# A change to a kernel

A Trainium2 kernel in Tile. Each change is traced through the code before it is run; then its result is given, and at the end why.

## The inputs

From the reference program:

~~~python
D_MODEL = 1024
BATCH = 1
SEQ = 1024
DEPTH = 2
CHUNK = 64
N_A_LAYERS = DEPTH // 2
N_B_LAYERS = DEPTH - N_A_LAYERS
GMLP_BLOCK = 128
GMLP_WIDTH = D_MODEL
GMLP_GROUPS = 8
GMLP_GROUP_DIM = GMLP_WIDTH // GMLP_GROUPS
N_HEADS = 16
HEAD_DIM = D_MODEL // N_HEADS
LEFT_CHUNKS = 8
BAND = (LEFT_CHUNKS + 1) * CHUNK
PAD = LEFT_CHUNKS * CHUNK
REL_CLIP = 128
REL_SIZE = 2 * REL_CLIP + 1
D_FF = ((8 * D_MODEL // 3 + 127) // 128) * 128
CONV_WIDTH = 3
EPS = 1e-6
NEG_INF = -1e30
kernel_name = "hybrid_gmlp_chunkattn_yoco_convffn"
_drawn_inputs = setup_inputs
def setup_inputs(seed: int = 0) -> dict:
    key = jax.random.key(seed)
    ks = jax.random.split(key, 20)
    nrm = lambda k, shape, s: jax.random.normal(k, shape, jnp.float32) * s
    gain = lambda k, shape: 1.0 + nrm(k, shape, 0.02)
    HD = N_HEADS * HEAD_DIM
    return {
        "x": nrm(ks[0], (BATCH, SEQ, D_MODEL), 1.0),
        "a_norm_g": gain(ks[1], (N_A_LAYERS, D_MODEL)),
        "a_w_in": nrm(ks[2], (N_A_LAYERS, D_MODEL, 2 * GMLP_WIDTH), D_MODEL ** -0.5),
        "a_v_norm_g": gain(ks[3], (N_A_LAYERS, GMLP_WIDTH)),
        "a_w_s": nrm(ks[4], (N_A_LAYERS, GMLP_GROUPS, GMLP_BLOCK, GMLP_BLOCK), GMLP_BLOCK ** -0.5),
        "a_b_s": 1.0 + nrm(ks[5], (N_A_LAYERS, GMLP_GROUPS, GMLP_BLOCK), 0.01),
        "a_w_out": nrm(ks[6], (N_A_LAYERS, GMLP_WIDTH, D_MODEL), GMLP_WIDTH ** -0.5),
        "kv_norm_g": gain(ks[7], (D_MODEL,)),
        "w_kv": nrm(ks[8], (D_MODEL, 2 * HD), D_MODEL ** -0.5),
        "b_norm_g": gain(ks[9], (N_B_LAYERS, D_MODEL)),
        "b_w_q": nrm(ks[10], (N_B_LAYERS, D_MODEL, HD), D_MODEL ** -0.5),
        "b_rel_bias": nrm(ks[11], (N_B_LAYERS, N_HEADS, REL_SIZE), 0.5),
        "b_w_o": nrm(ks[12], (N_B_LAYERS, HD, D_MODEL), HD ** -0.5),
        "f_norm_g": gain(ks[13], (DEPTH, D_MODEL)),
        "f_w_in": nrm(ks[14], (DEPTH, D_MODEL, 2 * D_FF), D_MODEL ** -0.5),
        "f_conv_w": nrm(ks[15], (DEPTH, CONV_WIDTH, 2 * D_FF), CONV_WIDTH ** -0.5),
        "f_conv_b": nrm(ks[16], (DEPTH, 2 * D_FF), 0.01),
        "f_w_down": nrm(ks[17], (DEPTH, D_FF, D_MODEL), D_FF ** -0.5),
        "final_norm_g": gain(ks[18], (D_MODEL,)),
    }
def setup_inputs(seed=0):
    import zlib
    import numpy as np
    out = dict(_drawn_inputs(seed))
    spreads = {}
    factors = {'a_norm_g': 2.825,
     'a_v_norm_g': 6.2,
     'a_b_s': 8.0,
     'kv_norm_g': 8.0,
     'b_norm_g': 8.0,
     'f_norm_g': 3.267,
     'f_conv_b': 6.822,
     'final_norm_g': 8.412,
     'b_rel_bias': 3.492}
    for name, (base, spread) in spreads.items():
        noise = np.random.default_rng([zlib.crc32(name.encode()), seed]).standard_normal(out[name].shape)
        drawn = base * np.exp(spread * noise) if base else spread * noise
        out[name] = __import__('jax').numpy.asarray(drawn.astype(out[name].dtype))
    for name, factor in factors.items():
        out[name] = (out[name] * factor).astype(out[name].dtype)
    return out
~~~

## The kernel

This version passes the check below. Parts that the changes do not touch are left out, as marked.

~~~python
from contextlib import ExitStack
from itertools import chain, cycle
import numpy as np
import concourse.bass as bass
import concourse.tile as tile
from concourse import mybir
from concourse._compat import with_exitstack
F32 = mybir.dt.float32
F32R = mybir.dt.float32r
AF = mybir.ActivationFunctionType
ALU = mybir.AluOpType
AX = mybir.AxisListType
PSUM = bass.MemoryType.PSUM
DRAM = bass.MemoryType.DRAM
P = 128
T = 1024
D = 1024
H = 512
KD = D // P
NB = T // P
FF = 2816
# ... lines 22 to 29 stand in the diff
C_CW = 48
C_CB = C_CW + 2 * 3 * 2 * NF
C_B256 = C_CB + 2 * 2 * NF
C_N = C_B256 + NH
def f32(ap):
    return ap.bitcast(F32)
@with_exitstack
def trunk(ctx: ExitStack, tc: tile.TileContext, x, a_win, a_wv, a_wst, a_bs, a_wout, w_kv, w_q, w_o,
          f_win, f_wdown, bias, cst, consts, fgain, out):
    nc = tc.nc
    V, S, G = nc.vector, nc.scalar, nc.gpsimd
    ctx.enter_context(tc.manual_schedule(engines={mybir.EngineType.PE}))
    clock, pending, inside = [0.0], [], [False]
    behind = {}
    def tick(n=H):
        clock[0] += max(n / 2400, 0.107) + 0.0025
        if inside[0]:
            return
        inside[0] = True
        while pending and pending[0][0] <= clock[0]:
            pending.pop(0)[2]()
        inside[0] = False
    def put_off(us, fn):
        pending.append((clock[0] + us, len(pending), fn))
        pending.sort(key=lambda e: e[0])
    def catch_up():
        while pending:
            pending.pop(0)[2]()
    cp = ctx.enter_context(tc.tile_pool(name="cp", bufs=1))
    yp = ctx.enter_context(tc.tile_pool(name="yp", bufs=16))
    wp = ctx.enter_context(tc.tile_pool(name="wp", bufs=4))
    dp = ctx.enter_context(tc.tile_pool(name="dp", bufs=1, space=DRAM))
    psum = {}
    def open_psum(n, bufs, small=4):
        psum["ctx"], psum["n"] = ExitStack(), n
        psum["a"] = psum["ctx"].enter_context(tc.tile_pool(name="pj", bufs=bufs, space=PSUM, reuse_waits="tile"))
        open_small(small)
    def open_small(bufs=4):
        psum["s"] = psum["ctx"].enter_context(tc.tile_pool(name="sm", bufs=bufs, space=PSUM, reuse_waits="tile"))
    raws = {}
    def open_raw(bufs):
        raws["ctx"] = ExitStack()
        raws["p"] = raws["ctx"].enter_context(tc.tile_pool(name="wr", bufs=bufs, reuse_waits="tile"))
    def new_raw(shape, name="raw"):
        return raws["p"].tile(shape, F32, tag="raw", name=name)
    def open_places():
        psum["ctx"], psum["turn"] = ExitStack(), ExitStack()
        psum["up"], psum["gate"] = [None] * 2, [None] * 2
        for i, ctx, side in ((0, "ctx", "right"), (1, "turn", "left")):
            pool = psum[ctx].enter_context(tc.tile_pool(name=f"pl{i}", bufs=1, space=PSUM, side=side, reuse_waits="tile"))
# ... lines 80 to 82 left out
    def close_psum():
        psum["ctx"].close()
    def psA(name):
        return psum["a"].tile([P, psum["n"]], F32, tag="ps", name=name)
    def psS(name):
        if "banks" in psum:
            return next(psum["banks"])
        return psum["s"].tile([P, H], F32, tag="ps", name=name)
    cc = cp.tile([P, C_N], F32, name="cc")
    ident = cp.tile([P, P], F32, name="ident")
# ... lines 93 to 100 left out
    def col(c):
        return cc[:, c:c + 1]
    def split(hi, lo, src, eng=V):
        behind[S] = S.copy(hi, src)
        return eng.tensor_tensor(lo, src, f32(hi), op=ALU.subtract)
    class Halves:
        def __init__(self, tiles):
            self.tiles = [t.rearrange("p (k c) -> p k c", c=P) for t in tiles]
        def __getitem__(self, i):
# ... lines 110 to 117 stand in the diff
                G.tensor_tensor(raw, raw, cc[:, gain:gain + KD].unsqueeze(2).broadcast_to([P, KD, P]), op=ALU.mult)
        if pool:
            w = tuple(pool.tile([P, T], F32R, tag=n, name=n).rearrange("p (k c) -> p k c", c=P) for n in ("whi", "wlo"))
# ... lines 121 to 126 left out
    def proj(ps, w, xs):
        for _ in products(ps, w, xs, range(KD), KD - 1):
            pass
    def products(ps, w, xs, ks, last):
        wh, wl = w
# ... lines 132 to 145 left out
    halves = [slice(0, H), slice(H, T)]
# ... lines 147 to 150 left out
        behind[G] = G.tensor_tensor(r[:, :n], v[:, :n], mhalf[:, :n], op=ALU.pow)
        return r
    def spread(r, pool, eng=None):
        bc = psS("bc")
# ... lines 155 to 170 left out
    def square_sum(acc, h, m, pool, cs=slice(0, H), apart=False, eng=(2,)):
        if m < 2:
            acc.append(pool.tile([P, H], F32, tag="acc", name="acc", bufs=accs[0]))
# ... lines 174 to 182 left out
        (G if m in eng else V).tensor_tensor(a, a, sq, op=ALU.add)
        if m == KD - 2 and not (apart and cs.start):
            V.tensor_tensor(a, a, acc[1][:, cs], op=ALU.add)
    def rstd_rows(acc, pool, then, cs=slice(0, H)):
        pt = psS("pm")
        sums = [acc[0][:, cs], *([acc[1][:, cs]] if len(acc) > 2 and cs.start else []), *acc[2:]]
        n = (cs.stop - cs.start) // P
        for k, a in enumerate(sums):
            for i in range(n):
                nc.tensor.matmul(pt[:, i:i + 1], a[:, i * P:(i + 1) * P], ones[:, 0:1], start=k == i == 0,
                                 stop=k == len(sums) - 1, skip_group_check=True)
                tick(0)
# ... lines 195 to 211 stand in the diff
        def __getitem__(self, i):
            t = i[1].start // H
            return self.parts[t][i[0], i[1].start - t * H:i[1].stop - t * H]
# ... lines 215 to 228 stand in the diff
    def new_x():
# ... lines 230 to 241 stand in the diff
                put_off(0.9 * k, lambda k=k: tile_k(k))
        put_off(waits[0], lambda: rstd_rows(acc, npl, lambda r: put_off(waits[1], lambda: scale(r))))
    def norm_second(h, acc, gain, X, wait=3.6):
        def scale(r):
            bc = spread(r, npl, S)
            def ys_of(k):
                return [[h[i][:, hs] for hs in halves] for i in (k, k + 4)]
            def part(n, k, new, y, eng=V):
                X[n][k] = b = new()
                split(*b, y, eng)
            def row(work, parts):
                for k, fn in enumerate(work):
                    fn(k)
# ... lines 255 to 263 stand in the diff
            def t2(k):
                (y11, y12), (y21, y22) = ys_of(k)
                V.tensor_tensor(y12, y22, y12, op=ALU.subtract)
# ... lines 267 to 273 stand in the diff
            late.extend(lambda k=k: part("T3", k, new_t, ys_of(k)[0][1]) for k in range(4))
            late.extend(lambda k=k: part("T4", k, new_t, ys_of(k)[1][0]) for k in range(4))
        put_off(wait, lambda: rstd_rows(acc, npl, lambda r: put_off(3.2, lambda: scale(r))))
    def product(ps, w, xs, first):
        wh, wl = (a.rearrange("p (k c) -> p k c", c=P) for a in w)
        for k in range(4):
            while xs[k] is None:
                pending.pop(0)[2]()
            nc.tensor.matmul(ps, wh[:, k, :], xs[k][0], start=first and k == 0, stop=False, skip_group_check=True)
            tick()
            nc.tensor.matmul(ps, wl[:, k, :], xs[k][0], start=False, stop=False, skip_group_check=True)
            tick()
        for k in range(4):
            nc.tensor.matmul(ps, wh[:, k, :], xs[k][1], start=False, stop=k == 3, skip_group_check=True)
            tick()
# ... lines 289 to 296 left out
    h_ctx = ExitStack()
    hp = h_ctx.enter_context(tc.tile_pool(name="hp", bufs=1, side="right", reuse_waits="tile"))
    npool_ctx = ExitStack()
    npl = npool_ctx.enter_context(tc.tile_pool(name="npl", bufs=3, side="right", reuse_waits="tile"))
    h_all, h = new_h(hp)
    hsave = [dp.tile([KD, P, T], F32, name=f"hsave{i}") for i in range(3)]
# ... lines 303 to 307 left out
    X = new_x()
    accs[0] = 3
    a_ctx, v_ctx, u_ctx = ExitStack(), ExitStack(), ExitStack()
    a1 = a_ctx.enter_context(tc.tile_pool(name="a1", bufs=1, reuse_waits="tile"))
    a2 = a_ctx.enter_context(tc.tile_pool(name="a2", bufs=2, reuse_waits="tile"))
    cw = v_ctx.enter_context(tc.tile_pool(name="cw", bufs=7, reuse_waits="tile"))
    a8 = v_ctx.enter_context(tc.tile_pool(name="a8", bufs=8, reuse_waits="tile"))
    ax = v_ctx.enter_context(tc.tile_pool(name="ax", bufs=2, reuse_waits="tile"))
    ws = a1.tile([P, KD, 2 * P], F32R, name="ws")
    bsb = a1.tile([P, KD, P], F32, name="bsb")
    ys = [[None] * KD, [None] * KD]
# ... lines 319 to 328 left out
        def load(self, j):
            t = self.t
            for i in range(4):
                self.xs[i][j] = a8.tile([P, H], F32, tag="x", name="xt")
                behind["x"] = nc.sync.dma_start(self.xs[i][j], x[t * H + i * P:t * H + (i + 1) * P, halves[j]])
# ... lines 334 to 361 left out
        def spread(self):
            rb[self.t] = a2.tile([P, H], F32, tag="rb", name="rb")
            S.copy(rb[self.t], spread(rs[self.t], npl))
# ... lines 365 to 369 left out
        def norm(self):
            V.tensor_reduce(self.vms, self.vst, axis=AX.X, op=ALU.add)
            vr[self.t] = rstd_of(self.vms, 4, npl)
# ... lines 373 to 375 left out
        def load(self, k, raw=None):
            raw = new_raw([P, 2, H]) if raw is None else raw
            nc.sync.dma_start(raw, a_wv[k * P:(k + 2) * P, self.cs].rearrange("(j p) c -> p j c", p=P))
            self.raw[k], self.raw[k + 1] = raw[:, 0, :], raw[:, 1, :]
        def split(self, k, lo=V):
            self.w[k] = new_w() if k == KD - 1 else tuple(cw.tile([P, H], F32R, tag=n, name=n) for n in ("ch", "cl"))
            split(*self.w[k], self.raw[k], lo)
    def by_tile(ps, t, n, c, ks=range(KD)):
        ns = slice(n * P, (n + 1) * P)
# ... lines 385 to 390 left out
        for _ in range(n):
# ... lines 392 to 400 left out
    pss = [[psA("vps") for _ in range(4)], None]
    todo = []
# ... lines 403 to 423 left out
        pss[1] = [(psS if n < 2 else psA)("vps") for n in range(4)]
# ... lines 425 to 466 left out
    a3 = u_ctx.enter_context(tc.tile_pool(name="a3", bufs=2, reuse_waits="tile"))
# ... lines 468 to 471 left out
        vh, vl = (a3.tile([P, H], F32R, tag=n, name=n) for n in ("vh", "vl"))
# ... lines 473 to 491 left out
        rows = [a3.tile([P, T], F32, tag="sr", name="sr") for _ in range(2)]
        for i in range(2):
            nc.sync.dma_start(rows[i], a_wout[m + 4 * i].rearrange("p k c -> p (k c)"))
        A = {f"A{n + 1}{k + 1}": rows[n][:, halves[k]] for n in range(2) for k in range(2)}
# ... lines 496 to 523 left out
    def out_a(after):
        psum["ctx"], psum["turn"] = ExitStack(), ExitStack()
        bank = {}
        for b, ctx, side in (("b", "ctx", "right"), ("a", "turn", "left")):
            pool = psum[ctx].enter_context(tc.tile_pool(name=f"po{b}", bufs=1, space=PSUM, side=side, reuse_waits="tile"))
            bank[b] = [pool.tile([P, H], F32, tag=f"o{i}", name="ops") for i in range(4)]
        with tc.tile_pool(name="dxa", bufs=4, reuse_waits="tile") as dx, \
                tc.tile_pool(name="dua", bufs=2, side="right", reuse_waits="tile") as du:
# ... lines 532 to 535 left out
            places = cycle([new_raw] * 4 + [lambda shape: dx.tile(shape, F32, tag="raw", name="raw")] * 4)
# ... lines 537 to 570 left out
                    s1[m] = du.tile([P, H], F32, tag="s1", name="s1", bufs=4)
# ... lines 572 to 609 left out
    def ffn(l, X):
        gs = {n: dp.tile([P, NP, H], F32, name=f"g{n}{l}") for n in RIGHT.values()}
        ds = {f"S{i}": dp.tile([P, NP, H], F32, name=f"dS{i}{l}") for i in range(1, 5)}
# ... lines 613 to 615 left out
        left = ExitStack()
        tpool["p"] = left.enter_context(tc.tile_pool(name=f"tp{l}", bufs=12, reuse_waits="tile"))
        f = {"a": left.enter_context(tc.tile_pool(name=f"fa{l}", bufs=4, reuse_waits="tile"))}
# ... lines 619 to 621 left out
        def open_right():
            catch_up()
            npool_ctx.close()
            f["S"] = right.enter_context(tc.tile_pool(name=f"fS{l}", bufs=4, side="right", reuse_waits="tile"))
# ... lines 626 to 634 left out
        blocks, ready, due, whole = {}, [], [], []
        state = [{"ps": [psum[n][j % 2] for n in ("up", "gate")], "a": [None, None]} for j in range(NF)]
        def load(j):
            raw = [new_raw([P, KD, P]) for _ in range(2)]
            for i in range(2):
                behind["load"] = nc.sync.dma_start(raw[i], f_win[l, i * NF + j])
            flat = [r.rearrange("p k c -> p (k c)") for r in raw]
            blocks[j] = {f"A{i + 1}{k + 1}": flat[i][:, halves[k]] for i in range(2) for k in range(2)}
# ... lines 643 to 654 left out
            src = block_sum(blocks[j], p if x else LEFT[p], lambda: f["S"].tile([P, H], F32, tag="S", name="S"), V)
# ... lines 656 to 693 left out
        for n, (j, p, x) in enumerate(steps):
# ... lines 695 to 734 left out
                behind["turn"] = V.tensor_tensor(g2, g2, st["s5"], op=ALU.add)
            elif p == 4:
                conv(j, 1)
                whole.append(j)
        gated(whole.pop())
# ... lines 740 to 746 stand in the diff
            entry.enter_context(tc.manual_schedule(
                engines={mybir.EngineType.Activation, mybir.EngineType.DVE, mybir.EngineType.SP}))
            steps = [(p, q) for p in (1, 6, 2, 7, 5, 4, 3) for q in range(NP)]
            ready, raw, sets = [], {}, [0]
            end = 4 if l else 1
            def load(p, q):
                n = min(2, NP - q)
                g, d = (dx.tile([P, 2, H], F32, tag="raw", name="raw") if (sets[0] % 4 >= 2) != (sets[0] >= 20) else new_raw([P, 2, H])
                        for _ in range(2))
                sets[0] += 1
                src = {1: wd[:, q:q + n, 0, halves[0]], 2: wd[:, q:q + n, 1, halves[0]],
# ... lines 758 to 763 left out
            def make():
# ... lines 765 to 778 left out
            order = {V: behind["turn"]}
            s1, acc = [None] * 4, [[], []]
            def whole(p, m, ps, cs=slice(0, H), sums=None):
                (h11, h12), (h21, h22) = ([h[i][:, hs] for hs in halves] for i in (m, m + 4))
                if p == 1:
                    s1[m] = du.tile([P, H], F32, tag="s1", name="s1", bufs=4)
                    S.copy(s1[m], ps)
                    return
                if p in (6, 7):
                    u = du.tile([P, H], F32, tag="u", name="u")
                    V.tensor_tensor(u, ps, s1[m], op=ALU.add)
                    for x in ((h12,) if p == 6 else (h21, h22)):
                        G.tensor_tensor(x, x, u, op=ALU.add)
                    return
# ... lines 793 to 798 stand in the diff
            for n, (p, q) in enumerate(steps):
                while len(ready) < min(n + 4, len(steps)):
                    make()
                if n in range(8, 24, 2):
                    k = n // 2 - 4
                    for hs in halves:
# ... lines 805 to 810 stand in the diff
                def tiles(m, todo, cs=slice(0, H)):
                    ps, ms = bank[b][m], slice(m * P, (m + 1) * P)
                    for k in todo:
# ... lines 814 to 834 left out
                if p == 4:
                    del psum["banks"]
                    psum["turn"].close()
                    open_small()
# ... lines 839 to 845 stand in the diff
        hp = h_ctx.enter_context(tc.tile_pool(name="hb", bufs=1, side="right", reuse_waits="tile"))
        h_all, h = new_h(hp)
        open_n(l)
    def open_n(l):
# ... lines 850 to 868 stand in the diff
    QE, QS, KM, KS = ([b0.tile([P, T], F32R, name=f"{n}0")] for n in ("qe", "qs", "km", "ks"))
    def constant_rows(c, places):
        oth = rows[c][1]
        for tl, off in ((QE[c], P), (KM[c], P + T)):
            for hs in halves:
                e = places()
# ... lines 875 to 945 stand in the diff
        return psum["a"].tile([P, H], F32, tag="po", name=name)
    def psP(name):
        return psum["a"].tile([P, H], F32, tag="pr", name=name)
    def load_o(k, t, pool=None):
        os_[t][k] = oh, ol = tuple(pool.tile([P, H], F32R, tag=n, name=n, bufs=KD) for n in ("oh", "ol")) if pool else new_y()
# ... lines 951 to 953 left out
    with tc.tile_pool(name="b1", bufs=1, reuse_waits="tile") as b1, \
            tc.tile_pool(name="b2", bufs=2, reuse_waits="tile") as b2, \
            tc.tile_pool(name="b3", bufs=3, reuse_waits="tile") as b3:
# ... lines 957 to 988 stand in the diff
                self.bt = b2.tile([P, 512], F32, tag="bias", name="bias")
                behind["bias"] = nc.sync.dma_start(self.bt, bias[hd])
                self.ma = b2.tile([P, NB], F32, tag="ma", name="ma")
                self.mb = b2.tile([P, NB], F32, tag="mb", name="mb")
            def block(self, b):
                c, bt, ma, mb = self.c, self.bt, self.ma, self.mb
# ... lines 995 to 1010 left out
            def row(self):
                row = 64 if self.c == 0 else 0
                ps = psS("mr")
                nc.tensor.transpose(ps[0:NB, 0:P], self.mb, ident)
                tick(0)
                mr = b2.tile([NB, P], F32R, tag="mr", name="mr")
                S.copy(mr, ps[0:NB, 0:P])
                behind["row"] = nc.sync.dma_start(f32(QE[self.c][row:row + 1, :]), f32(mr))
        marks = [None] * 3
        class Head:
# ... lines 1021 to 1024 left out
            def score(self, kb):
                c, bt = self.c, self.bt
# ... lines 1027 to 1033 left out
                def product(a, b):
                    ps = psS("st")[:, :b - a]
                    cols = slice(q0 + a, q0 + b)
                    nc.tensor.matmul(ps, KM[c][:, ks], QE[c][:, cols], start=True, stop=False)
                    tick(b - a)
                    nc.tensor.matmul(ps, KS[c][:, ks], QS[c][:, cols], start=False, stop=True)
                    tick(b - a)
                    return ps
                near = product(0, n if nq <= 4 else n2)
                marks[0] = V.tensor_tensor(pf[:, :n2], near[:, :n2], bt[:, :n2], op=ALU.add)
                S.activation(pf[:, :n2], pf[:, :n2], AF.Exp)
# ... lines 1045 to 1052 stand in the diff
            def value(self, kb):
                c, (ph, pl) = self.c, self.p.pop(kb)
                q0 = kb * P
# ... lines 1056 to 1072 left out
        class Pair:
# ... lines 1074 to 1076 left out
            def done(self, c, t, po):
                own, oth = rows[c]
# ... lines 1079 to 1106 left out
                def turned():
                    with tc.issue_after(marks[0].ins):
                        V.reciprocal(few, few)
                    s, r = dens[p][t]
                    nc.sync.dma_start(r.rearrange("c (p a) -> p c a", a=4), few.rearrange("p (c a) -> p c a", c=2))
                    for i in range(2):
                        nc.sync.dma_start(den[rows[i][0]], r[i].partition_broadcast(64))
                    put_off(waits[1], scale)
                def scale():
                    with tc.issue_after(marks[0].ins):
                        V.tensor_tensor(o, o, den, op=ALU.mult)
                    if stays:
                        os_[t][p] = new_y()
                        split(*os_[t][p], o)
                        return
                    split(oh, ol, o)
                    put_off(2.5 if p < LAST - 1 else 0, store)
                def store():
                    nc.sync.dma_start(osave[0, p, :, halves[t]], f32(oh))
                    nc.sync.dma_start(osave[1, p, :, halves[t]], f32(ol))
                if p == LAST:
# ... lines 1128 to 1152 stand in the diff
                ps = bank("wo")
                yield from products(ps, w, os_[0], range(LAST), None)
# ... lines 1155 to 1161 stand in the diff
            if i == 0:
                if c == 0:
# ... lines 1164 to 1176 stand in the diff
                    todo = [(m, lambda m=m: ws.pop(m), psP if m < 2 else psS) for m in range(6)]
                    fill = chain(fill, output(todo[:3]))
                if s - LAST * 2 * NB in loads:
                    m = loads.index(s - LAST * 2 * NB)
                    with ExitStack() as after:
                        for ins in marks:
                            after.enter_context(tc.issue_after(ins.ins))
                        ws[m] = load_w(w_o[m]) if m < 2 else load_w(w_o[m], new=new_y)
            if s == NH * NB - 6:
                for i2 in range(4):
                    place = f32(bt.tile([P, T], F32R, tag=("thi", "tlo")[i2 % 2], name="hr"))
                    for j in range(2):
                        hr.append(place[:, halves[j]])
                        with tc.issue_after(behind["row"].ins):
                            nc.sync.dma_start(hr[-1], hsave[1][2 * i2 + j, :, halves[0]])
            head.score(i)
            waiting.append((head, i))
# ... lines 1194 to 1211 stand in the diff
            for _ in range(n - n // 2):
                next(fill, None)
            if mx:
                for b in end.get(i, ()):
                    mx.block(b)
        for _ in fill:
            pass
        fill = output(todo[3:])
# ... lines 1220 to 1223 left out
        for _ in fill:
# ... lines 1225 to 1228 left out
    X = new_x()
    with tc.tile_pool(name="wo", bufs=2, reuse_waits="tile") as wop:
# ... lines 1231 to 1233 left out
        for t in range(2):
            acc = []
# ... lines 1236 to 1257 left out
        ps = psS("fin")
# ... lines 1259 to 1266 left out
        return yp.tile([P, H], F32, tag="yh", name="o")
    gained = []
    def final(n, acc, cs=slice(0, H)):
        if not fg:
            for j in range(2):
                fg.append(yp.tile([P, H], F32, tag="yl", name="fg"))
                nc.scalar.dma_start(fg[j], fgain[halves[j]].partition_broadcast(P))
        i0, blocks = cs.start // P, range(cs.start // P, cs.stop // P)
# ... lines 1275 to 1283 left out
        def scaled(r):
            for i in blocks:
                S.mul(gained[i], gained[i], r[:, i - i0:i - i0 + 1])
                store(1, i, 1, gained[i], nc.scalar if i0 else nc.sync)
                put_off(4.0, lambda i=i: rows(r, i, 0))
# ... lines 1289 to 1295 left out
    gs, ds = ffn(1, X)
# ... lines 1297 to 1347 left out
def kernel(**inputs):
# ... lines 1349 to 1352 left out
    for name, a in arrays_of(inputs).items():
        a = np.ascontiguousarray(a)
        arrays[f"in_{name}"] = a
        args.append(nc.dram_tensor(f"in_{name}", a.shape, mybir.dt.from_np(a.dtype), kind="ExternalInput").ap())
    args.append(nc.dram_tensor("out_0", (T, D), F32, kind="ExternalOutput").ap())
# ... lines 1358 to 1361 left out
~~~

## The check

Each version is built for the chip and then run in the instruction-level simulator with its race detector on. The run must end, and the outputs must be finite and agree with the reference within bounds. A version can fail by a data race, a semaphore race, a deadlock, NaN or inf, wrong values, a read of memory that it has not written, or a refusal by the build. The simulator fills memory that was never written with NaN and refuses most reads of bytes that still belong to an earlier tile. Tile gives a tile its slot at its first write; tiles of one tag take their slots in the order in which the code first writes them, while other ready work may be reordered; a deadlock over slots is found when the kernel is built.

## Change 1, to the kernel above

~~~diff
--- before.py
+++ after.py
@@ -22,8 +22,8 @@
 NF = FF // P
 NP = NF // 2
 NH = 16
-START = 58
-LAG = 2
+START = 60
+LAG = 3
 EPS = 1e-6
 NEG = -1e30
 C_AG, C_VG, C_KVG, C_BG, C_FG = 0, 8, 16, 24, 32
@@ -110,8 +110,8 @@
             return self.tiles[i[1] // 4][i[0], i[1] % 4, i[2]]
     def new_w():
         return wp.tile([P, H], F32R, tag="whi", name="whi"), wp.tile([P, H], F32R, tag="wlo", name="wlo")
-    def load_w(src, gain=None, pool=None, new=None, lo=None):
-        raw = new_raw([P, KD, P])
+    def load_w(src, gain=None, pool=None, new=None, lo=None, raw=None):
+        raw = new_raw([P, KD, P]) if raw is None else raw
         nc.sync.dma_start(raw, src)
         if gain is not None:
             with tc.issue_after(behind[G].ins):
@@ -195,17 +195,6 @@
         then(rstd_of(pt[:, :n], n, pool))
     def new_y():
         return yp.tile([P, H], F32R, tag="yh", name="yh"), yp.tile([P, H], F32R, tag="yl", name="yl")
-    def norm_tile(h, bc, k, gain, pool):
-        y = pool.tile([P, H], F32, tag="f", name="y")
-        if gain is None:
-            V.tensor_tensor(y, h, bc, op=ALU.mult)
-        else:
-            V.scalar_tensor_tensor(y, h, col(gain + k), bc, op0=ALU.mult, op1=ALU.mult)
-        yh, yl = new_y()
-        lo = split(yh, yl, y, V if k % 2 else G)
-        if k == KD - 1:
-            behind[V] = lo
-        return yh, yl
     class Row:
         def __init__(self, parts):
             self.parts = parts
@@ -215,14 +204,6 @@
     def new_h(pool):
         q = {jt: pool.tile([P, 4, H], F32, name="h%d%d" % jt) for jt in ((0, 1), (1, 0), (1, 1), (0, 0))}
         return q, [Row([q[k // 4, t][:, k % 4, :] for t in range(2)]) for k in range(KD)]
-    def norm(h, acc, t, gain, ys):
-        def scale(r):
-            bc = spread(r, npl, S)
-            def tile_k(k):
-                ys[t][k] = norm_tile(h[k][:, halves[t]], bc, k, gain, npl)
-            for k in range(KD):
-                put_off(0.9 * k, lambda k=k: tile_k(k))
-        put_off(9.0 if t else 8.5, lambda: rstd_rows(acc, npl, lambda r: put_off(2.9 if t else 6.0, lambda: scale(r))))
     LEFT = {1: "A11", 2: "A12", 3: "S4", 4: "A22", 5: "S1", 6: "S2", 7: "S3"}
     RIGHT = {1: "B11", 2: "B21", 3: "B22", 4: "T4", 5: "T1", 6: "T2", 7: "T3"}
     tpool, late = {}, []
@@ -230,12 +211,17 @@
         return {n: [None] * 4 for n in ("B12", *RIGHT.values())}
     def new_t():
         return tuple(tpool["p"].tile([P, H], F32R, tag=n, name=n) for n in ("th", "tl"))
+    def scaled(y, k, bc, gain):
+        if gain is None:
+            V.tensor_tensor(y, y, bc, op=ALU.mult)
+        else:
+            V.scalar_tensor_tensor(y, y, col(gain + k), bc, op0=ALU.mult, op1=ALU.mult)
     def norm_first(h, acc, gain, X, waits=(4.0, 6.0), lo=None):
         def scale(r):
             bc = spread(r, npl)
             def tile_k(k):
                 y = h[k][:, halves[0]]
-                V.scalar_tensor_tensor(y, y, col(gain + k), bc, op0=ALU.mult, op1=ALU.mult)
+                scaled(y, k, bc, gain)
                 X["B21" if k >= 4 else "B11"][k % 4] = b = new_y()
                 split(*b, y, lo or (V if k % 2 else G))
             for k in range(KD):
@@ -255,9 +241,8 @@
                     if k:
                         parts(k - 1)
                 parts(len(work) - 1)
-            def scaled(k):
-                y = h[k][:, halves[1]]
-                V.scalar_tensor_tensor(y, y, col(gain + k), bc, op0=ALU.mult, op1=ALU.mult)
+            def second(k):
+                scaled(h[k][:, halves[1]], k, bc, gain)
             def t1(k):
                 (y11, y12), _ = ys_of(k)
                 V.tensor_tensor(y11, y12, y11, op=ALU.subtract)
@@ -267,7 +252,7 @@
                 V.tensor_tensor(y22, y22, y11, op=ALU.subtract)
                 G.tensor_tensor(y21, y21, y22, op=ALU.subtract)
             with tc.manual_schedule(engines={mybir.EngineType.DVE}):
-                row([scaled] * KD, lambda k: part("B22" if k >= 4 else "B12", k % 4, new_y if k >= 4 else new_t,
+                row([second] * KD, lambda k: part("B22" if k >= 4 else "B12", k % 4, new_y if k >= 4 else new_t,
                                                   h[k][:, halves[1]], G if k % 2 else V))
                 row([t1] * 4, lambda k: part("T1", k, new_y, ys_of(k)[0][0]))
                 row([t2] * 4, lambda k: part("T2", k, new_t, ys_of(k)[1][1]))
@@ -740,7 +725,7 @@
         right.close()
         left.close()
         return gs, ds
-    def down(l, gs, ds, hold, after):
+    def down(l, gs, ds, hold, after, aside={}):
         wd = f_wdown[l].rearrange("(q e p) c -> p q e c", e=2, p=P)
         with tc.tile_pool(name=f"dx{l}", bufs=4, reuse_waits="tile") as dx, \
                 tc.tile_pool(name=f"du{l}", bufs=2, side="right", reuse_waits="tile") as du, ExitStack() as entry:
@@ -793,6 +778,8 @@
                 x, t, k = {2: (h11, 0, m), 5: (h22, 1, m), 4: (h21, 0, m + 4), 3: (h12, 1, m + 4)}[p]
                 x = x[:, cs]
                 behind["h"] = V.tensor_tensor(x, ps[:, cs], x, op=ALU.add)
+                if not l:
+                    nc.sync.dma_start(hsave[1][k, :, halves[t]], x)
                 square_sum(sums or acc[t], x, k, npl, cs, bool(sums))
             accs[0] = 4
             bank = {b: [psum[n][i][:, hs] for hs in halves for n in ("up", "gate")] for i, b in enumerate("ab")}
@@ -805,6 +792,8 @@
                         nc.sync.dma_start(h[k][:, hs], hold[k, :, hs])
                 if n == 24:
                     entry.close()
+                if n in aside:
+                    aside[n]()
                 b = "a" if p in (1, 2, 5, 3) else "b"
                 if n > len(steps) - end:
                     continue
@@ -839,7 +828,8 @@
                 if p in (4, 3):
                     after(int(p == 3), acc[int(p == 3)])
         accs[0] = 2
-        raws["ctx"].close()
+        if l:
+            raws["ctx"].close()
     def open_h(l):
         nonlocal h_ctx, h_all, h
         h_ctx = ExitStack()
@@ -850,19 +840,163 @@
         nonlocal npool_ctx, npl
         npool_ctx = ExitStack()
         npl = npool_ctx.enter_context(tc.tile_pool(name=f"nd{l}", bufs=3, side="right", reuse_waits="tile"))
-    ys = [[None] * KD, [None] * KD]
     gs, ds = ffn(0, X)
     open_n(0)
-    down(0, gs, ds, hsave[0], lambda t, acc: norm(h, acc, t, None, ys))
+    kd = [dp.tile([KD, P, T], F32, name=f"k{n}") for n in ("hi", "lo")]
+    vd = [dp.tile([KD, P, NB, P], F32, name=f"v{n}") for n in ("hi", "lo")]
+    kr_ctx = ExitStack()
+    kr = kr_ctx.enter_context(tc.tile_pool(name="kr", bufs=1, reuse_waits="tile"))
+    raw = [[[None] * 2 for _ in range(4)] for _ in range(2)]
+    def load_kv(i, m, n):
+        r = raw[i][m][n] = kr.tile([P, KD, P], F32, tag=f"r{m}{n}", name="kvraw")
+        nc.sync.dma_start(r, w_kv[KD * i + 4 * n + m])
+        G.tensor_tensor(r, r, cc[:, C_KVG:C_KVG + KD].unsqueeze(2).broadcast_to([P, KD, P]), op=ALU.mult)
+    def blocks(i, m):
+        flat = [raw[i][m][n].rearrange("p k c -> p (k c)") for n in range(2)]
+        return {f"A{n + 1}{k + 1}": flat[n][:, halves[k]] for n in range(2) for k in range(2)}
+    def minus(o, a, b, eng=G, op=ALU.subtract):
+        eng.tensor_tensor(o, a, b, op=op)
+    X = new_x()
+    def kv_second(acc):
+        def scale(r):
+            bc = spread(r, npl, S)
+            def part(n, k, src, eng):
+                X[n][k] = b = new_y() if n[0] == "B" else new_t()
+                split(*b, src, eng)
+            for k in (4, 5, 6, 7, 0, 1, 2, 3):
+                scaled(h[k][:, halves[1]], k, bc, None)
+                if k > 3:
+                    part("B22", k - 4, h[k][:, halves[1]], G if k % 2 else V)
+            q = [[[h[i][:, hs] for hs in halves] for i in (k, k + 4)] for k in range(4)]
+            for k in range(4):
+                (y11, y12), (y21, y22) = q[k]
+                minus(y11, y12, y11, V)
+                part("B12", k, y12, G)
+                minus(y12, y22, y12, G)
+                minus(y22, y22, y11, V)
+                part("T2", k, y22, V)
+                minus(y21, y21, y22, G)
+        put_off(7.5, lambda: rstd_rows(acc, npl, lambda r: put_off(3.2, lambda: scale(r))))
+    SUMS = {"T1": (0, 0), "T2": (1, 1), "T3": (0, 1), "T4": (1, 0)}
+    def kv():
+        left = ExitStack()
+        tpool["p"] = left.enter_context(tc.tile_pool(name="tk", bufs=7, reuse_waits="tile"))
+        pairs = [new_raw([P, 2, H]) for _ in range(4)]
+        s1, u2 = ([r[:, j, :] for r in pairs] for j in range(2))
+        order = (1, 2, 3, 6, 5, 7, 4)
+        items = [(i, p, m) for i in range(2) for p in order for m in range(4)]
+        turns = [(i, p) for i in range(2) for p in order]
+        tees = [(i, p) for i, p in turns if RIGHT[p][0] == "T"]
+        ready, pss, made = [], [None] * 4, {tees[0]: 4}
+        def make():
+            i, p, m = items[len(ready)]
+            A = blocks(i, m)
+            w = new_w()
+            if p == 7:
+                minus(A["A11"], A["A22"], A["A11"])
+            split(*w, A[{1: "A11", 2: "A12", 3: "A12", 6: "A11", 5: "A21", 7: "A11", 4: "A22"}[p]], G if p == 2 else V)
+            if p == 1:
+                minus(A["A21"], A["A21"], A["A22"], op=ALU.add)
+                minus(A["A11"], A["A21"], A["A11"])
+            elif p == 2:
+                minus(A["A12"], A["A12"], A["A11"])
+            elif p in (7, 4):
+                if i == 0:
+                    load_kv(1, m, int(p == 4))
+            ready.append(w)
+        def tee(turn, k):
+            n = RIGHT[turn[1]]
+            j, t = SUMS[n]
+            X[n][k] = b = new_t()
+            split(*b, h[4 * j + k][:, halves[t]], G if k % 2 else V)
+        def out(i, m, n, t, src, inside):
+            r = m + 4 * n
+            if i == 0:
+                hi, lo = (npl.tile([P, H], F32R, tag="acc", name=a, bufs=4) for a in ("khi", "klo"))
+                split(hi, lo, src, V if inside else G)
+                for d, x in ((kd[0], hi), (kd[1], lo)):
+                    nc.sync.dma_start(d[r, :, halves[t]], f32(x))
+                return
+            vT = src
+            if inside:
+                vT = npl.tile([P, H], F32, tag="f", name="vT")
+                S.copy(vT, src)
+            def turned():
+                pt = psS("vtr")
+                for b in range(4):
+                    nc.tensor.transpose(pt[:, b * P:(b + 1) * P], vT[:, b * P:(b + 1) * P], ident)
+                    tick(0)
+                hi, lo = (npl.tile([P, H], F32R, tag="acc", name=a, bufs=4) for a in ("vhi", "vlo"))
+                split(hi, lo, pt)
+                for d, x in ((vd[0], hi), (vd[1], lo)):
+                    nc.sync.dma_start(d[r, :, 4 * t:4 * t + 4, :], f32(x).rearrange("p (b c) -> p b c", c=P))
+            put_off(2.0, turned)
+        def whole(i, p, m, ps):
+            if p == 1:
+                S.copy(s1[m], ps)
+            elif p == 2:
+                out(i, m, 0, 0, ps, True)
+            elif p == 3:
+                V.tensor_tensor(u2[m], ps, s1[m], op=ALU.add)
+            elif p == 6:
+                V.tensor_tensor(u2[m], ps, u2[m], op=ALU.add)
+                V.tensor_tensor(s1[m], ps, s1[m], op=ALU.add)
+            elif p in (5, 7):
+                c = npl.tile([P, H], F32, tag="f", name="c")
+                V.tensor_tensor(c, ps, u2[m], op=ALU.add)
+                if p == 5:
+                    V.tensor_tensor(u2[m], ps, s1[m], op=ALU.add)
+                else:
+                    V.tensor_tensor(ps, ps, s1[m], op=ALU.add)
+                out(i, m, int(p == 7), 1, c, False)
+            else:
+                out(i, m, 1, 0, ps, True)
+        for n, (i, p, m) in enumerate(items):
+            while len(ready) < min(n + 4, len(items)):
+                make()
+            if p not in (2, 4):
+                pss[m] = psA("kv")
+            xs = X[RIGHT[p]]
+            if RIGHT[p][0] == "T" and m == 0:
+                for k in range(made.get((i, p), 0), 4):
+                    tee((i, p), k)
+            product(pss[m], ready[n], xs, p not in (2, 4))
+            ready[n] = True
+            whole(i, p, m, pss[m])
+            later = [t for t in tees if turns.index(t) > turns.index((i, p))]
+            if later and (turns.index(later[0]) == turns.index((i, p)) + 1):
+                nxt = later[0]
+                if nxt != tees[0] and made.get(nxt, 0) < 3:
+                    k = made.get(nxt, 0)
+                    if k == 0:
+                        X[RIGHT[nxt[1]]] = [None] * 4
+                    tee(nxt, k)
+                    made[nxt] = k + 1
+        wq = load_w(w_q[0], C_BG, raw=kr.tile([P, KD, P], F32, tag="r00", name="qraw"))
+        catch_up()
+        left.close()
+        return wq
+    def ahead(j):
+        for n in range(2):
+            load_kv(0, j, n)
+    down(0, gs, ds, hsave[0], lambda t, acc: kv_second(acc) if t else norm_first(h, acc, None, X, (8.5, 6.0)),
+         {60 + 3 * j: lambda j=j: ahead(j) for j in range(4)})
     close_psum()
-    open_psum(T, 2)
+    open_psum(H, 4)
+    wq = kv()
+    close_psum()
+    kr_ctx.close()
+    raws["ctx"].close()
+    npool_ctx.close()
+    h_ctx.close()
+    ys = [X["B11"] + X["B21"], X["B12"] + X["B22"]]
+    open_psum(H, 2)
     open_raw(3)
     osave = dp.tile([2, KD, P, T], F32, name="osave")
     dens = [[[dp.tile([2, H], F32, name=f"{n}{p}{t}") for n in ("den", "rden")] for t in range(2)] for p in range(KD - 1)]
     rows = [(slice(0, 64), slice(64, P)), (slice(64, P), slice(0, 64))]
-    def weights(p, what, pool=None):
-        return load_w(w_q[p] if what == "q" else w_kv[p + (KD if what == "v" else 0)],
-                      C_BG if what == "q" else C_KVG, pool)
+    def weights(p):
+        return load_w(w_q[p], C_BG)
     bt_ctx, b0_ctx = ExitStack(), ExitStack()
     bt = bt_ctx.enter_context(tc.tile_pool(name="bt", bufs=2, reuse_waits="tile"))
     b0 = b0_ctx.enter_context(tc.tile_pool(name="b0", bufs=1, reuse_waits="tile"))
@@ -875,71 +1009,24 @@
                 nc.sync.dma_start(e[oth], consts[oth, off + hs.start:off + hs.stop])
                 S.copy(tl[oth, hs], e[oth])
     parts = {}
-    def operand(p, what, w, t):
+    def operand(p, w, t):
         hs = halves[t]
         if t == 0:
-            if what == "v":
-                parts[p, what] = [b1.tile([P, NB, 64], F32R, tag=f"v{n}", name=f"v{n}") for n in ("hi", "lo")]
-            else:
-                parts[p, what] = [bt.tile([P, T], F32R, tag=f"t{n}", name=f"t{n}") for n in ("hi", "lo")]
-        hi, lo = parts[p, what]
-        if p == 0:
-            ps = ps2[what, t]
-        else:
-            ps = psP("qkv")
-            yield from products(ps, w, ys[t], range(KD), LAST)
-        if what == "q":
-            S.mul(hi[:, hs], ps, 0.125)
-            V.scalar_tensor_tensor(lo[:, hs], ps, 0.125, f32(hi[:, hs]), op0=ALU.mult, op1=ALU.subtract)
-        elif what == "k":
-            S.copy(hi[:, hs], ps)
-            V.tensor_tensor(lo[:, hs], ps, f32(hi[:, hs]), op=ALU.subtract)
-        else:
-            vT = b2.tile([P, H], F32, tag="vT", name="vT")
-            S.copy(vT, ps)
-            put_off(1.2, lambda: transpose_v(vT, t, hi, lo))
-    def stage(hd, cs):
+            parts[p] = [bt.tile([P, T], F32R, tag=f"t{n}", name=f"t{n}") for n in ("hi", "lo")]
+        hi, lo = parts[p]
+        ps = psP("qkv")
+        yield from products(ps, w, ys[t], range(KD), LAST)
+        S.mul(hi[:, hs], ps, 0.125)
+        V.scalar_tensor_tensor(lo[:, hs], ps, 0.125, f32(hi[:, hs]), op0=ALU.mult, op1=ALU.subtract)
+    def stage(hd, t):
         p, c = divmod(hd, 2)
         own, oth = rows[c]
-        q, k = parts[p, "q"], parts[p, "k"]
+        q, cs = parts[p], halves[t]
         G.memset(f32(QE[c][own.stop % P:own.stop % P + 1, cs]), 0.0)
-        for dst, src in ((KM[c][own], k[0]), (QE[c][own], q[0]), (QS[c][own], q[0]), (QS[c][oth], q[1]),
-                         (KS[c][own], k[1]), (KS[c][oth], k[0])):
-            nc.sync.dma_start(f32(dst[:, cs]), f32(src[own, cs]))
-    def first(what, t):
-        for _ in operand(0, what, None, t):
-            pass
-    wv_ctx = ExitStack()
-    wv = wv_ctx.enter_context(tc.tile_pool(name="wv", bufs=1, reuse_waits="tile"))
-    w2 = {what: weights(0, what, wv if what == "v" else None) for what in "qkv"}
-    ps2, psv = psA("qk"), psA("v")
-    ps2 = {("q", 0): ps2[:, 0:H], ("k", 0): ps2[:, H:T], ("v", 0): psv[:, 0:H], ("v", 1): psv[:, H:T]}
-    for what in "qkv":
-        proj(ps2[what, 0], w2[what], ys[0])
-    constant_rows(0, lambda: wv.tile([P, H], F32, tag="e", name="e", bufs=4))
-    first("q", 0)
-    first("k", 0)
-    stage(0, halves[0])
-    ps2["q", 1], ps2["k", 1] = psS("qk"), psS("qk")
-    for k in range(KD + 1):
-        while k < KD and ys[1][k] is None:
-            pending.pop(0)[2]()
-        for what in "vq":
-            wh, wl = w2[what]
-            for w, j, x in [(wh, k, 0), (wl, k, 0)] * (k < KD) + [(wh, k - 1, 1)] * (k > 0):
-                nc.tensor.matmul(ps2[what, 1], w[:, j, :], ys[1][j][x], start=w is wh and j == x == 0, stop=k == KD)
-                tick()
-    first("q", 1)
-    proj(ps2["k", 1], w2["k"], ys[1])
-    first("k", 1)
-    stage(0, halves[1])
-    wv_ctx.close()
-    catch_up()
-    for k in range(KD):
-        for hs in halves:
-            nc.scalar.dma_start(hsave[1][k, :, hs], h[k][:, hs])
-    npool_ctx.close()
-    h_ctx.close()
+        for dst, src in ((KM[c][own], kd[0][p]), (QE[c][own], q[0]), (QS[c][own], q[0]), (QS[c][oth], q[1]),
+                         (KS[c][own], kd[1][p]), (KS[c][oth], kd[0][p])):
+            src = src[own, cs]
+            nc.sync.dma_start(f32(dst[:, cs]), src if src.dtype == F32 else f32(src))
     LAST = KD - 1
     os_ = [[None] * KD, [None] * KD]
     def psO(name):
@@ -957,32 +1044,23 @@
         for place, n in ((QE, "qe"), (QS, "qs"), (KM, "km"), (KS, "ks")):
             place.append(b1.tile([P, T], F32R, name=f"{n}1"))
         VH, VL = ([b1.tile([P, NB, P], F32R, name=f"{n}{c}") for c in range(2)] for n in ("vh", "vl"))
-        constant_rows(1, lambda: b2.tile([P, H], F32, tag="o", name="e"))
         for c in range(2):
+            constant_rows(c, lambda: b2.tile([P, H], F32, tag="o", name="e"))
             oth = rows[c][1]
             G.memset(f32(VH[c][:, :, oth]), 1.0)
             G.memset(f32(VL[c][:, :, oth]), 0.0)
         def heads():
-            order = [(p, what) for p in range(1, KD) for what in ("q", "k", "v")]
-            w = weights(*order[0])
-            for n, (p, what) in enumerate(order):
-                nw = weights(*order[n + 1]) if n + 1 < len(order) else None
+            w = weights(1)
+            for p in range(1, KD):
+                nw = weights(p + 1) if p < LAST else None
                 for t in range(2):
-                    yield from operand(p, what, w, t)
+                    yield from operand(p, w, t)
                 w = nw
-        def transpose_v(vT, t, hi, lo):
-            pt = psS("vtr")
-            for i in range(4):
-                nc.tensor.transpose(pt[:, i * P:(i + 1) * P], vT[:, i * P:(i + 1) * P], ident)
-            ns = slice(t * 4, t * 4 + 4)
-            ptv = pt.rearrange("p (n c) -> p n c", c=P)
-            for c, vh, vl in ((0, VH[0][:, ns, 0:64], VL[0][:, ns, 0:64]), (1, hi[:, ns, :], lo[:, ns, :])):
-                src = ptv[:, :, rows[c][0]]
-                S.copy(vh, src)
-                V.tensor_tensor(vl, src, f32(vh), op=ALU.subtract)
-        def stage_v(p):
-            for dst, src in zip((VH[1], VL[1]), parts[p, "v"]):
-                nc.sync.dma_start(f32(dst[:, :, 64:P]), f32(src))
+        def stage_v(hd):
+            p, c = divmod(hd, 2)
+            own = rows[c][0]
+            for dst, src in ((VH[c], vd[0]), (VL[c], vd[1])):
+                nc.sync.dma_start(f32(dst[:, :, own]), src[p, :, :, own])
         class Max:
             def __init__(self, hd):
                 self.hd, self.c = hd, hd % 2
@@ -1045,8 +1123,8 @@
                 if nq > 2:
                     far = near[:, n2:] if nq <= 4 else product(n2, n)
                     S.activation(pf[:, n2:n], far, AF.Exp, bias=col(C_B256 + self.hd))
-                ph = b3.tile([P, 5 * P], F32R, tag="ph", name="ph")
-                pl = b3.tile([P, 5 * P], F32R, tag="pl", name="pl")
+                ph = b3.tile([P, 5 * P], F32R, tag="ph", name="ph", bufs=LAG + 1)
+                pl = b3.tile([P, 5 * P], F32R, tag="pl", name="pl", bufs=LAG + 1)
                 marks[1] = S.copy(ph[:, :n], pf[:, :n])
                 marks[2] = G.tensor_tensor(pl[:, :n], pf[:, :n], f32(ph[:, :n]), op=ALU.subtract)
                 self.p[kb] = (ph, pl)
@@ -1128,25 +1206,25 @@
                     for i in range(4):
                         put_off(0, lambda i=i: piece(i))
                     return
-                waits = (8.0, 8.0) if stays else (9.0, 9.0 if p < LAST - 1 else 6.5)
+                waits = (6.0, 6.0)
                 few = b2.tile([P, 8], F32, tag="few", name="few")
                 nc.sync.dma_start(few.rearrange("p (c a) -> p c a", c=2), dens[p][t][0].rearrange("c (p a) -> p c a", a=4))
                 put_off(waits[0], turned)
         for t in range(2):
-            first("v", t)
-        catch_up()
-        close_psum()
-        open_psum(H, 2)
-        stage(1, halves[0])
+            for _ in operand(0, wq, t):
+                pass
+            stage(0, t)
+        stage_v(0)
         mx = Max(0)
         for b in range(NB):
-            put_off(4.0 + 0.8 * b, lambda b=b: mx.block(b))
-        put_off(11.2, mx.row)
+            put_off((2.5 if b < 4 else 4.5) + 0.8 * b, lambda b=b: mx.block(b))
+        put_off(12.5, mx.row)
         fill = heads()
         early = 0
         while pending or early < START:
             next(fill)
             early += 1
+        stage(1, 0)
         def output(todo):
             for m, load, bank in todo:
                 w = load()
@@ -1155,7 +1233,7 @@
                 outs.append((m, w, ps))
         outs, head, waiting, ws = [], None, [], {}
         loads = [0, 2, 8, 10, 11, 12]
-        mid, end = {2: (1,), 3: (3,), 4: (5,), 5: (7,)}, {1: (0,), 2: (2,), 3: (4,), 4: (6,)}
+        mid, end = {1: (1,), 2: (3,), 3: (5,), 4: (7,)}, {0: (0,), 1: (2,), 2: (4,), 3: (6,)}
         for s in range(NH * NB):
             hd, i = divmod(s, NB)
             p, c = divmod(hd, 2)
@@ -1164,13 +1242,9 @@
                     pair = Pair(p)
                 head = Head(hd, mx.bt, pair.done)
                 mx = None
-            n = (6 if c else 12) + (1 - 2 * c if i == 0 else 0)
-            if p == LAST - 1 and c:
-                n = 3 if i < 4 else 6
-            if p == 0:
-                n = (144 - early) * (s + 1) // 16 - (144 - early) * s // 16
+            left = 7 * 48 - early
+            n = left * (s + 1) // (14 * NB) - left * s // (14 * NB) if p < LAST else 5
             if p == LAST:
-                n = 5
                 if c == 0 and i == LAG + 1:
                     for k in range(LAST - 1):
                         load_o(k, 0)
@@ -1194,18 +1268,18 @@
             if i == 0 and hd + 1 < NH:
                 mx = Max(hd + 1)
                 with tc.issue_after(behind["bias"].ins):
-                    stage(hd + 1, halves[1])
+                    stage(hd + 1, 1)
             if i == 6 and hd + 2 < NH:
-                stage(hd + 2, halves[0])
-            if i == (LAG if p < LAST else 5) and c == 0:
-                stage_v(p)
+                stage(hd + 2, 0)
+            if i == LAG and hd + 1 < NH:
+                stage_v(hd + 1)
             for _ in range(n // 2):
                 next(fill, None)
             if hd + 1 < NH:
                 for b in mid.get(i, ()):
                     mx.block(b)
-                if i == (6 if p < LAST - 1 else 5):
-                    put_off(0.5 if p < LAST - 1 else 2.0, mx.row)
+                if i == 5:
+                    put_off(0.3, mx.row)
             if len(waiting) > LAG:
                 h0, b = waiting.pop(0)
                 h0.value(b)
~~~

### Trace

1. The diff, hunk by hunk.
   - `START` 58→60, `LAG` 2→3.
   - `load_w` gains `raw=`. `norm_tile` and `norm` go, `scaled` comes, and `norm_second` renames its helper.
   - `down` gains `aside` and stores h to `hsave[1]`. Pool `wr` stays open when `l` is 0.
   - K and V are now computed once in `kv()`: pool `kr` (tags `r{m}{n}`, one slot each), pool `tk` (7), results to DRAM `kd` and `vd`.
   - `operand` makes q only, into `parts[p]` (pool `bt`, tags `thi`/`tlo`, two slots). `stage` reads K from `kd`, and `stage_v(hd)` reads V from `vd`.
   - `ph`/`pl` get `LAG + 1` slots.
   - The fill rate `n` becomes `left * (s + 1) // (14 * NB) - left * s // (14 * NB)`, with `left = 7 * 48 - early`.
   - `mid` and `end` move a step earlier, and `stage_v(hd + 1)` is called at `i == LAG` for every head but the last.

2. Is LAG 3 safe for `ph`/`pl`? After `waiting.append`, up to four entries wait (s-3..s), and then one is popped. Four live tiles meet four slots. That closes.

3. Does `stage_v(hd + 1)` at `i == 3` overwrite V still to be read? VH[c] of head hd+1 was last used by head hd-1. The entry popped at step i=2 is (hd-1, 7), so the last read is issued before i=3. Tile orders the write behind it.

4. Do the `kr` slots get refilled too early? `r{m}0` holds A11 and A12, read last in turns 7 and 3. `load_kv(1, m, 0)` is called in the p == 7 `make`, after its `split`. `r{m}1` holds A21 and A22. A21 is last split at p == 5, A22 at p == 4, and its refill follows that split. `qraw` takes `r00` after turn (1, 7). Program order is right, and Tile adds the waits.

5. PSUM in `kv`: `open_psum(H, 4)` gives 4 + 4 banks of 2 KiB, which is 8. After it, `open_psum(H, 2)` has tags `po` and `pr` with two slots each, plus 4 in `sm`: 8 again. The Trainium skill's PSUM page gives 8 banks per partition, so this fits.

6. yp: B11, B21, B22 and B12 take 4 `new_y` each, which is 16 of 16 slots per tag. They become `ys`. `ys[0] = B11 + B21` is the first half and `ys[1] = B12 + B22` the second. In `kv_second` the B12 split precedes `minus(y12, y22, y12)`, and Tile keeps that order. That agrees with what `operand` expects.

7. Is q for a pair ready when `stage` reads it? Writer: `S.mul(hi[:, hs], ps, 0.125)`, after the last yield of `products` in `operand(p, w, t)`. Reader: `nc.sync.dma_start(f32(dst[:, cs]), ...)` with `q, cs = parts[p], halves[t]`.
   The body of `products` is left out, so its yields must be counted from other lines. It issues 8 k-values × 3 matmuls = 24, and the diff's `7 * 48` agrees. The old constants confirm it: at hd=12, i=6 the old rate had consumed 13 + 5·12 = 73 for p=7, exactly 3·24 + 1, what k's first half needed. At hd=13, i=0 it had consumed 97 = 4·24 + 1, exactly k's second half. So an operand's result is issued on the next() following its 24 yields.

8. New requirement: the half t of pair p needs 48(p-1) + 24(t+1) + 1 calls.
   Early calls: `while pending or early < START`. The last visible entry is `mx.row` at 12.5 µs, and each fill tick adds 0.2158 µs, so at most about 58 calls clear it. With `START = 60`, early is 60 and `left` is 276. Total before step s's own calls: 60 + 276·s // 112, because `stage` stands ahead of `for _ in range(n // 2)`.
   - First pair: stage(2, 0) at s=6 needs 25 and has at least 60. stage(2, 1) at s=8 needs 49. Both are met.
   - Middle: stage(8, 1), p=4, at hd=7, s=56 needs 193 and has 60 + 138 = 198. Met.
   - stage(10, 0), p=5, at s=70 needs 217 and has 60 + 172 = 232. Met.
   - stage(10, 1), p=5, at hd=9, i=0, s=72 needs 241 and has 60 + 177 = 237. Four calls short.

9. Could a larger `early` rescue it, if hidden lines of `mx.block` put off more work? For s=72, early ≥ about 70 would do. For stage(14, 1) at hd=13, s=104 the need is 6·48 + 48 + 1 = 337. The total is early + (336 - early)·104 // 112, at most 336 whatever `early` is. With early 60 it is 60 + 256 = 316. So pair 7 misses on every value. stage(12, 1) at s=88 also misses: 276 against 289.

10. What does the short read meet? `parts[5]` was assigned on entering t=0, and its `hi[:, 0:512]` is written, so it owns a slot. Its columns 512..1023 are not written when the program issues `QE[c][own] <- q[0][own, 512:1024]`, and likewise `QS`. The `thi` and `tlo` tags have two slots, so pair 5 sits where pair 3 was and those columns hold pair 3's q. The write comes later in program order, so Tile can only order that write behind the read. Nothing makes the DMA wait for the right data. The simulator's rule refuses this read of bytes belonging to an earlier tile.

11. Remaining places: the left-out parts of pools prevent a full SBUF total. The `kv_second` callbacks use `tpool["p"]`, set at the start of `kv()`. They are due 10.7 µs after the last turn of `down`, and no line shown pops them sooner. No other fault stands out.

12. Weighing: the underfed fill of steps 8–10 follows from program order, so it is certain on every schedule, met at head 9 or by head 13 at the latest. The expected failure is a read of q's second half before it is written, in bytes last holding another pair's tile.

Verdict before the run: it reads memory that it has not written, or goes out of bounds (chance of passing: 6 in 100).

### Result

The version read memory that it had not written, or went out of bounds.

~~~text
RuntimeError: Attempt to read data for sbuf tensor thi_11970 (id: 2138) accessed memory that's potentially conflicting with
  - thi_10707 (line 1015, id: 1927)
~~~

## Trying a fix

Steps 8 to 10 found this. In the message `thi_11970` is the later pair's q, read by `stage`; `thi_10707`, of line 1015, still owns the unwritten bytes. Repair: pair 7 needs 337 calls before s=104, so the rate must spread `7 * 48 + 1 - early` over 13 heads.

~~~diff
--- before.py
+++ after.py
@@ -1243,6 +1243,6 @@
                 head = Head(hd, mx.bt, pair.done)
                 mx = None
-            left = 7 * 48 - early
-            n = left * (s + 1) // (14 * NB) - left * s // (14 * NB) if p < LAST else 5
+            left = 7 * 48 + 1 - early
+            n = left * (s + 1) // (13 * NB) - left * s // (13 * NB) if p < LAST else 5
             if p == LAST:
                 if c == 0 and i == LAG + 1:
~~~

With `early` 60, the totals at s=72, 88 and 104 are 251, 294 and 337 against 241, 289 and 337. A faster fill could write pair p+2 before `stage(2p+1, 1)`, but at s=16 it has 102 calls, under 121, and later pairs also have room. Head 13 gets idle `next(fill, None)` calls, so put-off work fires somewhat later there. The remaining risk lies in left-out lines and in faults that the first one hid. Chance of passing: 77 in 100.

The patched version gave wrong values.

~~~text
output 0 (1, 1024, 1024): relative error 9.376e-01 (under 2e-2 is asked for); farthest at (0, 605, 762): -29.62788963317871 for 23.773380279541016
~~~

### A second try, on top of the first

The first fault is gone; the run now ends, and a fault it hid shows. The message puts the farthest error at token 605, in the half `halves[1]`. In `down`, `k` only counts the tiles that `square_sum` has taken: for `p == 5` the table gives `h22`, which is half 1 of `h[m + 4]`, with `k` = `m`; for `p == 3` it gives `h12`, half 1 of `h[m]`, with `m + 4`. Change 1's added store uses `k` as the row of `hsave[1]`, so rows 0..3 and 4..7 swap in half 1, and the residual read back after attention is wrong. Half 0 (`p` 2 and 4) is right. The old copy used the row of `h`. The store needs row `m + 4` for `p` 4 and 5, else `m`; `k` must stay for `square_sum`.

~~~diff
--- before.py
+++ after.py
@@ -780,5 +780,5 @@
                 behind["h"] = V.tensor_tensor(x, ps[:, cs], x, op=ALU.add)
                 if not l:
-                    nc.sync.dma_start(hsave[1][k, :, halves[t]], x)
+                    nc.sync.dma_start(hsave[1][m + 4 * (p in (4, 5)), :, halves[t]], x)
                 square_sum(sums or acc[t], x, k, npl, cs, bool(sums))
             accs[0] = 4
~~~

Every row and half of `hsave[1]` is still written once, now with its own data, and no size or order changes. The signs of the seven products in `kv`, recounted, give K and V rightly, and `stage` and `stage_v` read matching rows. The remaining risk is a second value fault in left-out lines, such as the residual loads of half 1. Chance of passing: 93 in 100.

The patched version passed the check.

The run confirms that the row index was the remaining fault; the patched version was not run on a chip. Together the two patches cure both faults. The rate patch gives up q fill work in head 13, where the calls are idle. It was not run without a fault beside it until this try, and its exact count rests on the 24 yields of the left-out `products`. The row could also be put in the tuple beside `k`.

## Why change 1 failed

The deciding rule for the first fault is the check's own: most reads of bytes that still belong to an earlier tile are refused, this DMA's among them. Program order must place the result of `operand` ahead of the `stage` that reads it. Before the change the old rate did this: it gave 97 calls over the eight steps of an even head, exactly what k's second half needed.

A chip would be harmed: the late write is ordered behind the DMA, so the old pair's q would be copied (not run).

The second fault has another rule: a store's row must be the row of the tile it saves. A swapped row is written memory of the right size, so only the comparison with the reference sees it. The old copy looped over `h[k]` and `hsave[1][k, :, hs]` with one `k`, which kept the two together.

The trace in hindsight. The forecast was right; steps 8 to 10 decided it, and their counts hold. Step 11 is false in one sentence and loose in another.

"No other fault stands out": the added store to `hsave[1]` saved swapped rows in the second half. The second run gave wrong values, and the patched version, which differs from it in that store alone, passed.

"no line shown pops them sooner" passes over `product`, whose `pending.pop(0)[2]()` runs a callback before its time if an operand is still missing. By the printed clock it is not needed for `kv_second`: `B22` is first read after 96 ticks of `kv()`, about 20.7 µs, against the 10.7 µs of step 11. An early pop there would be harmless too, since `kv()` sets `tpool["p"]` first.

Step 7 rested on the left-out body of `products`; the old rates agree with its 24, and the passing run is consistent with it. Step 8's `early` of 60 is an estimate, but step 9's bound of 336 needs none.

To carry over. When a generator's work is re-spread over a loop, count the calls made before each consumer's step, the last pair included, against the call on which the result is actually issued. When an index is reused for a new store, check that it names the row being stored.
